# A change to a kernel

A Trainium2 kernel in raw Bass. Each change is traced through the code before it is run; then its result is given, and at the end why.

## The inputs

From the reference program:

~~~python
D_MODEL = 1024
BATCH = 1
SEQ = 512
DEPTH = 1
MIX_WIDTH = D_MODEL
MLSTM_WIDTH = D_MODEL // 2
MLSTM_HEADS = 4
MLSTM_HEAD_DIM = MLSTM_WIDTH // MLSTM_HEADS
CHUNK = 64
CONV_WIDTH = 4
POOL_WIDTH = MIX_WIDTH - MLSTM_WIDTH
POOL_WINDOWS = (2, 4, 8, 16)
POOL_GROUP = POOL_WIDTH // len(POOL_WINDOWS)
N_IN = 4 * MLSTM_WIDTH + 2 * MLSTM_HEADS + POOL_WIDTH
MEM_LEN = 256
XATTN_HEADS = 4
XATTN_HEAD_DIM = D_MODEL // XATTN_HEADS
N_EXPERTS = 16
N_GROUPS = 4
EXPERTS_PER_GROUP = N_EXPERTS // N_GROUPS
TOP_K = 2
D_EXPERT = D_MODEL // 4
MOE_BLOCK = 128
DEEPNORM_ALPHA = (2 * DEPTH) ** 0.25
DEEPNORM_BETA = (8 * DEPTH) ** -0.25
LN_EPS = 1e-5
GRID_W = 64
CTX_LEN = 256
N_MIXERS = 3
HY_ORDER = 2
HY_FILTER_WIDTH = 64
HY_EMB_DIM = 33
HY_INNER_MLPS = 2
HY_DECAY_TARGET = 1e-2
HY_SHORT_DECAY_PCT = 0.3
HY_LONG_DECAY_PCT = 1.5
RW_HEAD_DIM = 64
RW_HEADS = D_MODEL // RW_HEAD_DIM
RW_DECAY_LORA = max(32, int(round(1.8 * D_MODEL ** 0.5 / 32)) * 32)
RW_GN_EPS = 64e-5
def setup_inputs(seed=0):
    out = dict(first_inputs(seed))
    for name, value in second_inputs(seed + 1).items():
        if name != "x":
            out[name + "_2"] = value
    return out
def setup_inputs(seed=0):
    import zlib
    import numpy as np
    out = dict(_drawn_inputs(seed))
    spreads = {}
    factors = {'b_i': 64.0,
     'head_norm_g': 4.231,
     'router_bias': 2.877,
     'ln_moe_b': 2.857,
     'hy_b_in_2': 3.639,
     'hy_conv_b_2': 3.456,
     'hy_f_b1_2': 2.795,
     'hy_f_freq_2': 8.0,
     'hy_b_out_2': 3.732,
     'pool_scale': 3.311}
    for name, (base, spread) in spreads.items():
        noise = np.random.default_rng([zlib.crc32(name.encode()), seed]).standard_normal(out[name].shape)
        drawn = base * np.exp(spread * noise) if base else spread * noise
        out[name] = __import__('jax').numpy.asarray(drawn.astype(out[name].dtype))
    for name, factor in factors.items():
        out[name] = (out[name] * factor).astype(out[name].dtype)
    return out
~~~

## The kernel

This version passes the check below. Parts that the changes do not touch are left out, as marked.

~~~python
from contextlib import ExitStack
import numpy as np
import concourse.bass as bass
from concourse import mybir
P = 128
D = 1024
KD = D // P
S = 512
ST = S // P
MEM = 256
HEADS = 4
DH = 128
# ... lines 13 to 26 left out
UNIT = 2048
COLS = UNIT // KD
RING = 5
# ... lines 30 to 32 left out
WHOLE = 12
# ... lines 34 to 39 left out
ALU = mybir.AluOpType
ACT = mybir.ActivationFunctionType
AX = mybir.AxisListType.X
STREAM = [("mod", 24), ("in", 10), ("mix", 4), ("xkv", 8), ("xq", 4), ("xo", 4), ("hyin", 12), ("hyout", 4)]
BASE = {}
_n = 0
for _name, _units in STREAM:
    BASE[_name] = _n
    _n += _units
UNITS = _n
HIGH = 4
MOE1_UNITS = 6 * PAIRS - 3
HYOUT_SLOT = [5, 0, 1, 4]
BY_SLOTS = [(0, 1), (4, 3)]
BACK_SLOT = 2
TURN = {name: BASE[name] - BASE["in"] for name, _ in STREAM[1:]}
HYIN_END = TURN["hyin"] + 12
IN_ORDER = (0, 1, 2, 3, 4, 5, 8, 9, 6, 7)
MOD_EARLY = 16
MOD_SUMS = 4
SPECTRUM_AT = [(2 * f + 1, 2 * f + 2) for f in range(6)] + [(13, 13), (14, 15)]
def starting_at(p):
    return [f for f, at in enumerate(SPECTRUM_AT) if at[0] == p]
def ending_at(p):
    return [f for f, at in enumerate(SPECTRUM_AT) if at[1] == p]
HY_FIRST = 3
def split_slot(n):
# ... lines 67 to 72 stand in the diff
    return 1 if p == PAIRS - 1 else 2
ROWS_BACK = 156
PADS = 3
ROOT_ROWS = ROWS_BACK + 2 * ST + 3 * KD + KD
TURN_OF = [0, 1, 12, 2, 8, 3, 13, 4, 9, 5, 14, 6, 10, 7, 11, 15]
FIRST_SPILL = min(p for p in range(PAIRS) if TURN_OF[p] >= NE // 2)
def first_up(p):
    return 0 if p == 0 else 6 * p - 2
VECS = [("conv", 32), ("head_g", 4), ("pool_scale", 4), ("ln_mix_g", 8), ("ln_mix_b", 8), ("ln_x_g", 8),
        ("ln_x_b", 8), ("ln_moe_g", 8), ("ln_moe_b", 8), ("mod_b", 48), ("ln_g2", 16), ("ln_b2", 16),
        ("hy_b_in", 24), ("hy_conv_w", 72), ("hy_conv_b", 24), ("hy_f_bias", 16), ("hy_b_out", 8), ("c", 8)]
VAT = {}
_n = 0
for _name, _units in VECS:
    VAT[_name] = _n
    _n += _units
NVEC = _n
TWO_PI = 6.283185307179586
PI_HI = 6.28125
PI_LO = TWO_PI - PI_HI
ROUND = 12582912.0
PI_IN = 3.1415925
QUARTERS = 4
QC = D // QUARTERS
CHUNKS = 2 * QUARTERS
HALF = S // 2
def folded_tables():
# ... lines 100 to 148 left out
class Count:
# ... lines 150 to 154 left out
    def inc(self, ins, by=1):
        ins.then_inc(self.sem, by)
        self.n += by
# ... lines 158 to 168 left out
def build(nc, ins, out):
    with ExitStack() as ctx:
# ... lines 171 to 179 left out
        ring = under("ring", [P, WHOLE, UNIT])
        w_low = [part(f"weights_low{r}", [P, UNIT]) for r in range(RING + 1)]
        w_high = [part(f"weights_high{r}", [P, UNIT]) for r in range(HIGH)]
# ... lines 183 to 217 left out
        tiny = sb("tiny", [P, 4, 8])
# ... lines 219 to 232 left out
        mod_in.append(ring[:, RING, :].rearrange("p (k n) -> p k n", k=KD))
# ... lines 234 to 256 left out
        k_out = ring[:, RING1, :].rearrange("p (a j n) -> p a j n", a=2, j=4)
        fw3 = ring[:, RING1 + 1, :]
        window = [ring[:, RING1 + 2, 1024 * b:1024 * b + 1024].rearrange("p (k n) -> p k n", k=ST) for b in range(2)]
# ... lines 260 to 295 left out
        picked = [ring[:, 0:2, :].rearrange("p a (t n) -> p (a t) n", n=D), region(4, 0, ST, D)]
# ... lines 297 to 307 left out
        pos_late, pos_early = [ring[:, RING + 1 - h, :].rearrange("p (k n) -> p k n", n=S // 2) for h in range(2)]
# ... lines 309 to 313 left out
        back_table = ring[:, BACK_SLOT, :].rearrange("p (m k n) -> p m k n", m=4, k=2)
        folded = [ring[:, 9, 1024 * b:1024 * b + 1024].rearrange("p (m a n) -> p m a n", m=2, a=2) for b in range(2)]
        zf_first = w_high[(HYIN_END - 4) % HIGH]
# ... lines 317 to 323 left out
        by_kc = [ring[:, BY_SLOTS[b][0], :].rearrange("p (j a n) -> p j a n", j=4, a=2) for b in range(2)]
        by_ks = [ring[:, BY_SLOTS[b][1], :].rearrange("p (j a n) -> p j a n", j=4, a=2) for b in range(2)]
        k_in = [ring[:, 6 + b, :].rearrange("p (a j n) -> p a j n", a=2, j=4) for b in range(2)]
# ... lines 327 to 344 left out
        def two_units(r):
            return ring[:, r:r + 2, :].rearrange("p a n -> p (a n)")
# ... lines 347 to 364 left out
        ln_stat = scratch[:, :, 0:P]
# ... lines 366 to 369 left out
        s_used = sem("units_used")
# ... lines 371 to 413 left out
        s_rstd = sem("rstd")
# ... lines 415 to 419 left out
        s_lnc = sem("ln_centred")
# ... lines 421 to 471 left out
        def _(sp):
            used = Count(s_used)
            turn = [0]
            arrived = s_arrived
            def load(src, columns=WIDE, held=None):
                slots = len(arrived)
                slot_ = turn[0] % slots
                if used.i is not None or turn[0] >= slots:
                    sp.wait_ge(s_used, used.at(1 - slots))
                dst = moe2_slot[slot_][:, 0:columns] if arrived is s_arrived2 else ring[:, slot_, :]
                if held is None:
                    sp.dma_start(dst, src).then_inc(arrived[slot_], 16)
                else:
                    sp.dma_start(dst, src, cond=held).then_inc(arrived[slot_], 16)
                used.n += 1
                turn[0] += 1
                return slot_
# ... lines 489 to 498 left out
            sp.dma_start(ring[:, 0, 0:half], ins["stream"][BASE["in"]][:, 0:half]).then_inc(s_first, 16)
            sp.dma_start(x[:, 2:4, :], ins["x"][:, 2:4, :]).then_inc(s_x[1], 16)
            sp.dma_start(ring[:, 0, half:UNIT], ins["stream"][BASE["in"]][:, half:UNIT]).then_inc(arrived[0], 16)
# ... lines 502 to 539 left out
            sp.wait_ge(s_used, used.at())
# ... lines 541 to 580 left out
            assert phase_a == TURN["hyin"] and phase_a % RING == 0
            last_up, last_down = MOE1_UNITS - 11, MOE1_UNITS - 7
            assert [(last_up + 2 + n) % RING1 for n in range(2)] == [HY_FIRST, HY_FIRST + 1]
            sp.wait_ge(s_used, TURN["hyin"] + last_up + 4)
            for u in range(2):
                sp.dma_start(ring[:, HY_FIRST + u, :], ins["stream"][BASE["hyin"] + u])\
# ... lines 587 to 590 left out
            sp.wait_ge(s_used, TURN["hyin"] + last_down + 2)
            sp.dma_start(pos_early, ins["pos"][:, :, S // 2:S]).then_inc(s_pos, 16)
            sp.wait_ge(s_used, used.at(-2))
# ... lines 594 to 597 left out
            for u in range(2, 12):
                load(ins["stream"][BASE["hyin"] + u])
# ... lines 600 to 602 left out
            def spectrum_in(i):
                order, q = i // QUARTERS, i % QUARTERS
                sp.dma_start(ring[:, 6 + i % 2, :].rearrange("p (r n) -> p r n", r=8),
                             ins["spectra"][2 * (q // 2) + order, :, :, QC * (q % 2):QC * (q % 2) + QC])\
                    .then_inc(s_kin[i % 2], 16)
            def hyout_in(u):
                sp.dma_start(ring[:, HYOUT_SLOT[u], :], ins["stream"][BASE["hyout"] + u]).then_inc(s_hyo[u], 16)
                used.n += 1
            sp.wait_ge(s_used, uses_through(HYIN_END - 2))
            sp.wait_ge(s_kst, 16 * CHUNKS)
            spectrum_in(0)
            sp.dma_start(ring[:, BACK_SLOT, :], back_const).then_inc(s_tab, 16)
            sp.wait_ge(s_used, uses_through(HYIN_END - 1))
# ... lines 616 to 627 left out
            with sp.Fori(0, NE // 2) as i:
                used.enter(i, 24)
                for name in ("w1", "w3"):
                    for k in range(KD // 2):
                        for e in range(2):
                            if name == "w1" and 2 * k + e in freed_by:
                                sp.wait_ge(s_used, uses_through(freed_by[2 * k + e]))
# ... lines 635 to 651 left out
        def _(pool):
# ... lines 653 to 716 left out
            for p in range(PAIRS):
                if p + 2 < PAIRS:
                    pool.wait_ge(s_used, TURN["hyin"] + first_up(p) + 1)
# ... lines 720 to 737 left out
            for i in range(CHUNKS):
# ... lines 739 to 744 left out
                pool.tensor_tensor(kc[:, :, 0, :], kc[:, :, 0, :], ks[:, :, 1, :], ALU.subtract).then_inc(s_k, 1)
# ... lines 746 to 752 left out
        def _(pe):
            bk_a = Banks(psum, [0, 1, 2, 3], s_ma, s_ea)
            bk_d = Banks(psum, [4, 5, 6, 7], s_md, s_ed)
            unit_no = Count(s_used)
# ... lines 757 to 763 left out
            def mm(o, lhs, rhs, start, stop, ends=None, tr=False):
# ... lines 765 to 768 left out
                if ends is not None:
                    ends.filled.inc(ins_)
# ... lines 771 to 779 left out
            def unit():
                slots = len(arrived)
                slot_ = turn[0] % slots
                turns = turn[0] // slots + 1
                v = 16 * turns if unit_no.i is None else unit_no.i * (16 * unit_no.per // slots) + 16 * turns
                pe.wait_ge(arrived[slot_], v)
                turn[0] += 1
                unit_no.n += 1
                return moe2_slot[slot_] if arrived is s_arrived2 else ring[:, slot_, :]
            def used():
                owed.append(s_used)
            def enter(i, rounds, per_units, per_a, per_d):
                unit_no.enter(i, per_units)
                bk_a.filled.enter(i, per_a)
                bk_d.filled.enter(i, per_d)
                return turn[0], rounds
            def leave(entry):
                t0, rounds = entry
                for c_ in (unit_no, bk_a.filled, bk_d.filled):
                    c_.leave(rounds)
                turn[0] = t0 + unit_no.per * rounds
            low_parts = Count(s_wlo)
            tiles_split = [0]
            def split_unit(wait=True):
                n, slot_ = low_parts.n, split_slot(low_parts.n)
                if wait:
                    pe.wait_ge(s_wlo, low_parts.at(1))
# ... lines 807 to 813 stand in the diff
                mm(o, lhs[1], rhs[0], False, stop, ends if stop else None)
            def project(units, high, low, b, n=S, fresh=0, halves=False, busy=0, then=lambda u: None,
                        ahead=lambda u, j: None):
                for u in range(units):
                    if u == 0 and fresh:
                        w = split_unit(not halves)
                        o = [begin(b), begin_next(b)]
                        keep_busy(o[0], busy)
                        for k in range(KD):
                            if halves and k == 0:
                                pe.wait_ge(s_fwlo, 1)
                            if halves and k == KD // 2:
                                pe.wait_ge(s_wlo, low_parts.n)
                            if k < fresh:
                                tiles_split[0] += 1
                                pe.wait_ge(s_flo, tiles_split[0])
                            for j in range(2):
                                at = slice(COLS * k + P * j, COLS * k + P * j + P)
                                product(o[j][:, 0:n], [w_[:, at] for w_ in w], [high[:, k, :], low[:, k, :]],
                                        k == 0, k == KD - 1, b)
                        used()
                        then(u)
                        continue
                    w = split_unit()
                    for j in range(COLS // P):
                        ahead(u, j)
                        o = begin(b)
# ... lines 841 to 867 left out
            ln_no = [0]
# ... lines 869 to 881 left out
            def along_rows(stat, ready=lambda: None, first=0):
                o = begin(bk_d)
                keep_busy(o, first)
                ready()
                for t in range(ST):
                    pick = ident[:, 32 * t:32 * t + 1].broadcast_to([P, P])
                    mm(o[:, P * t:P * t + P], pick, stat, True, True, bk_d if t == ST - 1 else None)
            def layer_norm(src, sq, ready, means=token_means):
                means(src, ready)
                read(bk_d)
                along_rows(ln_stat[:, 0, :])
                token_means(sq, lambda k: pe.wait_ge(s_lnq, KD * ln_no[0] + k + 1), 4, 1)
                ln_no[0] += 1
                along_rows(ln_stat[:, 1, :], lambda: pe.wait_ge(s_rstd, HEADS + ln_no[0]), 6)
# ... lines 896 to 1029 left out
            def after_values(u):
                if u == 0:
                    pe.wait_ge(s_rstd, HEADS + ln_no[0])
                    along_rows(ln_stat[:, 1, :])
# ... lines 1034 to 1037 left out
            along_rows(ln_stat[:, 0, :])
            project(4, mem_high, mem_low, bk_a, MEM, fresh=2)
            token_means(region(5), lambda k: pe.wait_ge(s_lnq, k + 1))
            ln_no[0] += 1
# ... lines 1042 to 1268 left out
                    for j in range(4):
                        n = 4 * half + j
                        mm(o[:, P * j:P * j + P], x_tok[:, t, P * n:P * n + P], ident[:], True, True,
                           bk_a if j == 3 else None, tr=True)
            def tile_sums(*sums):
                for k in range(KD):
                    for o, src, t in sums:
                        mm(o[32 * t:32 * t + 32, 0:P], mean_w[:, 0:32], src[:, k, P * t:P * t + P], k == 0,
                           k == KD - 1, bk_d if k == KD - 1 and t == ST - 1 else None)
            def means_of(t):
                if t < 2:
                    pe.wait_ge(s_px, t + 1)
                else:
                    pe.wait_ge(s_rowe, 2 * (t - 1))
                return means_o, x, t
            def squares_of(t):
                pe.wait_ge(s_lnq, KD * ln_no[0] + 2 * t + 2)
                return squares_o, region(2), t
            for t in range(ST - 1):
                rows_turned(t, begin_next(bk_d))
            means_o, squares_o = begin(bk_d), begin_next(bk_d)
            pe.wait_ge(s_ed, bk_d.filled.at(3 - len(bk_d.banks)))
            rows_turned(ST - 1, bk_d.bank(2))
            tile_sums(means_of(0), means_of(1))
            tile_sums(squares_of(0), means_of(2))
            tile_sums(squares_of(1), means_of(ST - 1))
            tile_sums(squares_of(2), squares_of(ST - 1))
# ... lines 1296 to 1302 stand in the diff
            bk_f = bk_d
            def fold_turned(i):
                pe.wait_ge(s_fold, i + 1)
                for a in range(2):
                    o = begin(bk_t)
                    for k in range(2):
                        for m in range(2):
                            mm(o[:, QC * k + P * m:QC * k + P * m + P], folded[i % 2][:, m, a, P * k:P * k + P],
                               ident[:], True, True, bk_t if k == 1 and m == 1 else None, tr=True)
            def forward(i):
                pe.wait_ge(s_te, 2 * i + 2)
                for j in range(4):
                    o = begin(bk_f)
                    odd, r = j // 2, j % 2
                    for cs in range(2):
                        part = odd ^ cs
                        for k in range(2):
                            product(o[:, QC * cs:QC * cs + QC],
                                    [f[:, 2 * cs + odd, k, P * r:P * r + P] for f in fold_table],
                                    [z[:, part, k, :] for z in z_parts(i)],
                                    k == 0, k == 1, bk_f if cs == 1 else None)
            def inverse(i):
                pe.wait_ge(s_k, 2 * i + 2)
                c, s_ = by_kc[i % 2], by_ks[i % 2]
                for m in range(2):
                    o = begin(bk_i)
                    for pq in range(2):
# ... lines 1330 to 1360 left out
            along_rows(ln_stat[:, 0, :])
            keep_busy(begin(bk_a), 4)
            sums = [begin(bk_d), begin_next(bk_d)]
            for k in range(KD + 1):
                if k < KD:
                    pe.wait_ge(s_lnc, KD * ln_no[0] + k + 1)
# ... lines 1367 to 1369 left out
                if k:
                    pe.wait_ge(s_lnq, KD * ln_no[0] + k)
# ... lines 1372 to 1374 left out
            ln_no[0] += 1
# ... lines 1376 to 1383 left out
            pe.wait_ge(s_rstd, HEADS + ln_no[0])
            for t in range(ST):
                pick = ident[:, 32 * t:32 * t + 1].broadcast_to([P, P])
                mm(o[:, P * t:P * t + P], pick, ln_stat[:, 1, :], True, True, bk_a if t == ST - 1 else None)
# ... lines 1388 to 1490 left out
            for k in range(KD + 1):
                for n, (src, done) in enumerate(((x, k), (region(3), k - 1))):
# ... lines 1493 to 1496 left out
                    else:
                        pe.wait_ge(s_lnq, KD * ln_no[0] + done + 1)
                    for t in range(ST):
                        last = done == KD - 1 and t == ST - 1
                        mm(stats[n][32 * t:32 * t + 32, 0:P], mean_w[:, 0:32], src[:, done, P * t:P * t + P],
                           done == 0, done == KD - 1, bk_a if last else None)
            ln_no[0] += 1
            along_rows(ln_stat[:, 0, :], lambda: pe.wait_ge(s_row, 4))
            along_rows(ln_stat[:, 1, :], lambda: pe.wait_ge(s_rstd, HEADS + ln_no[0] + 2), 9)
        @block.scalar
        def _(act):
            bk = Banks(psum, [0, 1, 2, 3], s_ma, s_ea)
            step = Count(s_astep)
            inv_var = [0]
            ln_no = [0]
            def take():
                act.wait_ge(s_ma, bk.filled.at(1))
                o = bk.bank()
                bk.filled.n += 1
                return o
            def empty(o, dst, func=ACT.Identity, **more):
                bk.emptied.inc(act.activation(dst, o, func, **more))
            def let_go(o):
                bk.emptied.inc(act.activation(tiny[0:1, 0, 7:8], o[0:1, 0:1], ACT.Copy))
            high_parts = Count(s_whi)
            def split(units=1):
                for _ in range(units):
                    n = high_parts.n
                    if n < HYIN_END:
                        act.wait_ge(s_arrived[split_slot(n)], 16 * (n // RING + 1))
# ... lines 1527 to 1534 stand in the diff
                for k in range(KD):
                    act.wait_ge(s_lnc, KD * ln_no[0] + k + 1)
                    act.activation(sq[:, k, :], cen[:, k, :], ACT.Square).then_inc(s_lnq, 1)
                act.activation(tiny[0:1, 0, 6:7], zero[0:1, :], ACT.Sqrt)
                yield
                rstd(ln_stat[:, 1, :], ln_stat[:, 1, :])
                yield
                scale_out(cen, gain, shift, dst, parted, then)
            def scale_out(cen, gain, shift, dst, parted=False, then=lambda k: None):
                for k in range(KD):
                    act.wait_ge(s_lnm, KD * ln_no[0] + k + 1)
                    act.activation(dst[:, k, :], cen[:, k, :], ACT.Identity, bias=shift(k), scale=gain(k))\
                       .then_inc(s_lno, 1)
                    if parted:
                        high(f_high[:, k, :], cen[:, k, :], ACT.Identity, bias=shift(k), scale=gain(k))
                    then(k)
                ln_no[0] += 1
            def rstd(dst, src):
                inv_var[0] += 1
                act.wait_ge(s_rv, inv_var[0])
                act.activation(dst, src, ACT.Sqrt).then_inc(s_rstd, 1)
            def whole(steps):
                for _ in steps:
                    pass
            def modulation(first):
                empty(take()[:, 0:4], modc[:, 2 * first:2 * first + 4])
            def modulation_products(u):
                b = modulation_slot(u)
                act.wait_ge(s_min[b], 16 * modulation_use(u))
                for k in range(KD):
                    ins_ = act.activation(mod_in[b][:, k], mod_in[b][:, k], ACT.Copy, scale=csil[:, k:k + 1])
# ... lines 1566 to 1568 left out
            act.activation(tiny[0:1, 0, 6:7], zero[0:1, :], ACT.Copy)
# ... lines 1570 to 1574 left out
            act.activation(w_high[0][:, 0:half], ring[:, 0, 0:half], ACT.Copy).then_inc(s_fwhi, 1)
# ... lines 1576 to 1579 left out
            high_parts.inc(act.activation(w_high[0][:, half:UNIT], ring[:, 0, half:UNIT], ACT.Copy))
# ... lines 1581 to 1605 left out
            def values_out(u, t):
# ... lines 1607 to 1609 left out
                bk.emptied.inc(ins_)
# ... lines 1611 to 1615 left out
            step.inc(act.activation(rows[2], rows[2], ACT.Exp, scale=-1.0))
# ... lines 1617 to 1770 left out
                                  y_last[CAP * n:CAP * n + CAP, 0:512]).then_inc(s_yst[p % 2], 16)
            def spectrum_out(f, odd):
                if f and not odd:
                    act.wait_ge(s_kst, 16 * f)
                for j in range(2 * odd, 2 * odd + 2):
                    empty(take().rearrange("p (a n) -> p a n", a=2), k_out[:, :, j, :])
                if odd and f + 1 < CHUNKS:
                    act.wait_ge(s_ea, bk.emptied.at())
                    q, order = f // 2, f % 2
                    act.dma_start(ins["spectra"][2 * (q // 2) + order, :, :, QC * (q % 2):QC * (q % 2) + QC],
                                  k_out.rearrange("p a j n -> p (a j) n")).then_inc(s_kst, 16)
            silu_of(0)
            for p in range(1, PAIRS - 1):
                if p == 1:
                    hidden_out(0)
                silu_of(p)
                for f in starting_at(p):
                    act.wait_ge(s_folds, 2 * f + 2)
                    act.activation(tap_parts[0], tap_fold, ACT.Copy).then_inc(s_tfh, 1)
                block_out(p - 1)
                hidden_out(p)
                for f, (first, second) in enumerate(SPECTRUM_AT):
                    for odd, at in enumerate((first, second)):
                        if at == p and p < PAIRS - 2:
                            spectrum_out(f, odd)
            silu_of(PAIRS - 1)
            act.wait_ge(s_used, TURN["hyin"] + MOE1_UNITS - 3)
# ... lines 1798 to 1803 stand in the diff
                o = take()
                if n == PADS - 1:
                    bk.emptied.inc(act.activation(tiny[0:1, 0, 7:8], o[0:1, 0:1], ACT.Copy), PADS)
            act.activation(tiny[0:1, 0, 6:7], zero[0:1, :], ACT.Sqrt)
            act.wait_ge(s_pos, 16)
            for k in range(KD):
                ins_ = act.activation(pos_early[:, k, :], pos_early[:, k, :], ACT.Identity, bias=vcol("ln_moe_b", k))
            ins_.then_inc(s_posb, 1)
            def normal_rows(t):
                over, shift = row_stat(t, 14), row_stat(t, 15)
                act.wait_ge(s_rowv, t + 1)
                step.inc(act.activation(over, over, ACT.Sqrt))
                act.wait_ge(s_astep, step.at())
                step.inc(act.activation(shift, shift, ACT.Copy, scale=over))
                act.wait_ge(s_astep, step.at())
                act.activation(x_tok[:, t, :], x_tok[:, t, :], ACT.Identity, bias=shift, scale=over).then_inc(s_rown, 1)
            def rows_out(t, half):
                o = take()
                for n in range(4):
                    k = 4 * half + n
                    ins_ = act.activation(x[:, k, P * t:P * t + P], o[:, P * n:P * n + P], ACT.Identity,
                                          bias=vcol("ln_moe_b", k), scale=vcol("ln_moe_g", k))
                return ins_
            def squares_of(t):
                for half in range(2):
                    if t >= 2:
                        act.wait_ge(s_rowe, 2 * (t - 2) + half + 1)
                    elif half == 0:
                        act.wait_ge(s_px, t + 1)
                    tiles = slice(4 * half, 4 * half + 4)
                    act.activation(region(2)[:, tiles, P * t:P * t + P], x[:, tiles, P * t:P * t + P], ACT.Square)\
                        .then_inc(s_lnq, 1)
            normal_rows(0)
            for t in range(2):
                normal_rows(t + 1)
                for half in range(2):
                    bk.emptied.inc(rows_out(t, half))
            normal_rows(ST - 1)
            bk.filled.n += 4
            f = CHUNKS - 1
            act.dma_start(ins["spectra"][2 * (f // 4) + f % 2, :, :, QC * (f // 2 % 2):QC * (f // 2 % 2) + QC],
                          k_out.rearrange("p a j n -> p (a j) n")).then_inc(s_kst, 16)
            squares_of(0)
            squares_of(1)
            squares_of(2)
            squares_of(ST - 1)
            bk.emptied.inc(act.activation(tiny[0:1, 0, 7:8], zero[0:1, :], ACT.Copy), 4)
# ... lines 1851 to 1857 stand in the diff
                    act.activation(z_parts(i)[0][:, a], psum[:, a, :].rearrange("p (k n) -> p k n", k=2), ACT.Copy)\
                        .then_inc(s_bhi, 1)
            for n in range(3 * KD):
                if n == 3 * KD - 1:
                    high_of_fold(0)
                o = take()
                if n >= 2:
                    act.wait_ge(s_uc, n - 1)
                empty(o, hy_row[:, n % 2, :], bias=vcol("hy_b_in", n))
                if n % 2 == 1 and n < 2 * 9:
                    split()
            for i in range(CHUNKS + 1):
                if i + 1 < CHUNKS:
                    high_of_fold(i + 1)
                if i:
                    order, q = (i - 1) // QUARTERS, (i - 1) % QUARTERS
                    act.wait_ge(s_fold, i)
                    for m in range(2 * q, 2 * q + 2):
                        z = u_hy[0][:, m, :]
                        act.activation(z, z, ACT.Copy, scale=z_gain[:, 8 * order + m:8 * order + m + 1]).then_inc(s_zb, 1)
                    if i == CHUNKS - 2:
                        split()
                    if i == CHUNKS:
                        act.wait_ge(s_tf, 2 * CHUNKS)
                        split()
                    if order:
                        act.wait_ge(s_z1, i)
# ... lines 1885 to 1891 left out
            for k in range(KD):
                act.wait_ge(s_lnc, KD * ln_no[0] + k + 1)
                act.activation(region(5)[:, k, :], region(2)[:, k, :], ACT.Square).then_inc(s_lnq, 1)
            act.activation(tiny[0:1, 0, 6:7], zero[0:1, :], ACT.Sqrt)
            rstd(ln_stat[:, 1, :], ln_stat[:, 1, :])
# ... lines 1897 to 1902 left out
            for k in range(KD):
                act.wait_ge(s_lnm, KD * ln_no[0] + k + 1)
                act.activation(x[:, k, :], region(2)[:, k, :], ACT.Identity, bias=vcol("ln_b2", k),
                               scale=vcol("ln_g2", k)).then_inc(s_lno, 1)
            ln_no[0] += 1
# ... lines 1908 to 1928 left out
            rstd(ln_stat[:, 1, :], ln_stat[:, 1, :])
            for k in range(KD):
                act.wait_ge(s_lnm, KD * ln_no[0] + k + 1)
# ... lines 1932 to 1934 left out
        def _(dve):
# ... lines 1936 to 1938 left out
            ln_no = [0]
# ... lines 1940 to 1944 left out
            def done(ins_):
                bk.emptied.inc(ins_)
            def let_go(o):
                done(dve.tensor_copy(tiny[0:1, 1, 7:8], o[0:1, 0:1]))
            def after_bank():
                dve.wait_ge(s_ed, bk.emptied.at())
            def do(ins_):
                step.inc(ins_)
            def after():
                dve.wait_ge(s_step, step.at())
            def tt(dst, a, b, op):
                return dve.tensor_tensor(dst, a, b, op)
            def ts(dst, a, s1, op0, s2=None, op1=None):
                if op1 is None:
                    return dve.tensor_scalar(dst, a, s1, None, op0)
                return dve.tensor_scalar(dst, a, s1, s2, op0, op1)
            def stt(dst, a, scal, b, op0, op1):
                return dve.scalar_tensor_tensor(out=dst, in0=a, scalar=scal, in1=b, op0=op0, op1=op1)
            def inverse_var(o, dst, scale, eps):
                done(ts(dst, o, scale, ALU.mult, eps, ALU.add))
                after_bank()
                dve.reciprocal(dst, dst).then_inc(s_rv, 1)
                inv_var[0] += 1
                dve.wait_ge(s_rstd, inv_var[0])
            low_parts = Count(s_wlo)
            tiles_split = [0]
            banks_split = Count(s_bhi)
            def split(units=1):
                for _ in range(units):
# ... lines 1974 to 1980 stand in the diff
                banks_split.n += 1
                o = b.bank()
                b.filled.n += 1
                b.emptied.inc(tt(dst, o[:, 0:n], high.bitcast(F32), ALU.subtract))
            def low(dst, src, high):
                tiles_split[0] += 1
                dve.wait_ge(s_fhi, tiles_split[0])
                tt(dst, src, high.bitcast(F32), ALU.subtract).then_inc(s_flo, 1)
            def layer_norm(src, cen, eps=LN_EPS, between=lambda: None, inside=lambda: None, low_out=None):
                done(dve.tensor_copy(ln_stat[:, 0, :], take()[:, 0:P]))
                o = take()
                for k in range(KD):
                    tt(cen[:, k, :], src[:, k, :], o, ALU.subtract).then_inc(s_lnc, 1)
                let_go(o)
                between()
                inv_var[0] += 1
                done(ts(ln_stat[:, 1, :], take()[:, 0:P], eps, ALU.add))
                after_bank()
                dve.reciprocal(ln_stat[:, 1, :], ln_stat[:, 1, :]).then_inc(s_rv, 1)
                inside()
                o = take()
                for k in range(KD + 2):
                    if k < KD:
                        tt(cen[:, k, :], cen[:, k, :], o, ALU.mult).then_inc(s_lnm, 1)
                    if k == KD - 1:
                        let_go(o)
                    if k >= 2 and low_out is not None:
                        low_out(k - 2)
                ln_no[0] += 1
# ... lines 2010 to 2014 left out
            tt(w_low[0][:, 0:half], ring[:, 0, 0:half], w_high[0][:, 0:half].bitcast(F32), ALU.subtract)\
# ... lines 2016 to 2018 left out
            dve.wait_ge(s_whi, low_parts.at(1))
            low_parts.inc(tt(w_low[0][:, half:UNIT], ring[:, 0, half:UNIT], w_high[0][:, half:UNIT].bitcast(F32),
                             ALU.subtract))
# ... lines 2022 to 2025 left out
            def gates_first():
# ... lines 2027 to 2029 left out
                after_bank()
                stt(rows[2], rows[1], -1.0, rows[1], ALU.mult, ALU.max).then_inc(s_gb, 1)
            def gates_rest():
                dve.wait_ge(s_gl, 1)
                do(stt(rows[1], rows[1], 0.0, rows[2], ALU.min, ALU.subtract))
# ... lines 2035 to 2037 left out
                tt(rows[0], rows[0], rows[3], ALU.subtract).then_inc(s_row, 1)
# ... lines 2039 to 2056 left out
            def network(n):
# ... lines 2058 to 2061 left out
                after_bank()
                do(ts(r, a, 1.0 / TWO_PI, ALU.mult, ROUND, ALU.add))
                after()
                do(ts(r, r, ROUND, ALU.subtract))
# ... lines 2066 to 2092 left out
            for g in range(4):
# ... lines 2094 to 2102 left out
                do(stt(pooled[:, g, :], cur[:, 16:528], 1.0 / POOLW[g], u_pad[:, 16:528], ALU.mult, ALU.subtract))
                do(tt(route[:, 0, 0:16], cur[:, 16:32], pool16[:, g, :], ALU.mult))
                after()
                tt(pooled[:, g, 0:16], route[:, 0, 0:16], u_pad[:, 16:32], ALU.subtract).then_inc(s_pool, 1)
# ... lines 2107 to 2136 left out
            def scale(h):
# ... lines 2138 to 2147 left out
                dve.wait_ge(s_rstd, inv_var[0])
# ... lines 2149 to 2184 left out
            after_bank()
# ... lines 2186 to 2198 left out
            def shifted(h):
                if h >= 2:
                    dve.wait_ge(s_pread, h - 1)
                for t in range(ST):
# ... lines 2203 to 2205 left out
                    done(ts(p_exps[h % 2][:, t, :], o[:, 0:MEM], soft(h, t, 0), ALU.subtract))
# ... lines 2207 to 2223 left out
            after_bank()
# ... lines 2225 to 2319 left out
            do(tt(high_at, ends_at, spilled, ALU.subtract))
# ... lines 2321 to 2323 left out
            do(tt(shift, first64[:], high_at, ALU.subtract))
# ... lines 2325 to 2330 left out
            after_bank()
# ... lines 2332 to 2343 left out
            do(ts(upper, upper, ROUND, ALU.subtract))
# ... lines 2345 to 2362 left out
            after_bank()
# ... lines 2364 to 2377 left out
            def filter_low(f):
                dve.wait_ge(s_tfh, f + 1)
                tt(tap_parts[1], tap_fold, tap_parts[0].bitcast(F32), ALU.subtract).then_inc(s_tfl, 1)
# ... lines 2381 to 2386 left out
            def filter_taps(f):
# ... lines 2388 to 2394 left out
                after_bank()
                dve.memset(tiny[0:1, 0, 5:6], 0.0).then_inc(s_tapw, 1)
            def filter_folds(f):
                fwd, bwd = both_taps[:, :, 0, :], both_taps[:, :, 1, :]
                tt(even_odd[:, 0], fwd, bwd, ALU.add).then_inc(s_eo, 1)
                tt(even_odd[:, 1], fwd, bwd, ALU.subtract).then_inc(s_eo, 1)
                dve.wait_ge(s_eo, 2 * f + 2)
                tt(tap_fold[:, 1], even_odd[:, :, 0:2, :], even_odd[:, :, 2:4, :], ALU.subtract).then_inc(s_folds, 1)
# ... lines 2403 to 2412 left out
            def router_parts():
# ... lines 2414 to 2416 left out
                after_bank()
                do(ts(bias, bias, route[:, 5, 1:2], ALU.subtract))
# ... lines 2419 to 2431 left out
            def router_summed():
                done(dve.tensor_copy(route[:, 5, 8:57], take()[:, 0:49]))
                after_bank()
# ... lines 2435 to 2457 left out
            for p in range(PAIRS):
# ... lines 2459 to 2461 left out
                if p < PAIRS - 1:
                    up_part, at = o[:, FE:2 * FE], slice(0, P)
                else:
                    up_part, at = o[CAP:P, 0:FE], slice(CAP, P)
                tt(hid[at, p % 2, :], up_part, silu1[at, p % 2, :], ALU.mult).then_inc(s_hid, 1)
                dve.wait_ge(s_hid, p + 1)
                let_go(o)
                if p == PAIRS - 1:
                    split()
                for f in starting_at(p):
                    filter_low(f)
                if 0 < p < PAIRS - 1:
                    block_turned(p + 1)
                for f in starting_at(p):
                    filter_size(f)
                if p == 1:
                    dve.wait_ge(s_xrow, 16 * ST)
                    do(ts(x_tok, x_tok, ALPHA, ALU.mult))
                for f in ending_at(p):
                    filter_sums(f)
                    if f + 1 < CHUNKS:
                        filter_taps(f + 1)
                        filter_folds(f + 1)
                if p == 3:
                    bias_sum()
                if p == 4:
                    router_parts()
# ... lines 2489 to 2494 stand in the diff
            after()
            do(tt(z_gain[:], z_gain[:], filt_rn[:], ALU.add))
            after()
            do(dve.reciprocal(filt_rn[:], z_gain[:]))
            after()
            do(ts(minus_rn[:], filt_rn[:], -1.0, ALU.mult))
            do(tt(z_gain[:], tap0[:], filt_rn[:], ALU.mult))
            after()
            f_at = VAT["hy_f_bias"]
            do(tt(z_gain[:], z_gain[:], vec[:, f_at:f_at + 16], ALU.add))
            after()
            router_tables()
            for t in range(ST):
                dve.wait_ge(s_back[t][0], 16)
                do(stt(x_tok[:, t, :], picked[0][:, t, :], gate_of[:, 0, t:t + 1], x_tok[:, t, :], ALU.mult, ALU.add))
                after()
                dve.wait_ge(s_back[t][1], 16)
                stt(x_tok[:, t, :], picked[1][:, t, :], gate_of[:, 1, t:t + 1], x_tok[:, t, :], ALU.mult, ALU.add)\
                    .then_inc(s_cmb, 1)
                dve.wait_ge(s_cmb, t + 1)
                for half in range(2):
                    do(dve.bn_stats(row_stat(t, 6 * half, 6), x_tok[:, t, 512 * half:512 * half + 512]))
                after()
                do(dve.bn_aggr(row_stat(t, 12, 2), row_stat(t, 0, 12)))
                after()
                do(ts(row_stat(t, 15), row_stat(t, 12), -1.0, ALU.mult))
                do(ts(row_stat(t, 14), row_stat(t, 13), LN_EPS, ALU.add))
# ... lines 2522 to 2524 left out
                dve.wait_ge(s_ma, ROWS_BACK + 2 * t + half + 1)
                o = psum[:, (2 * t + half) % 4, :]
                for n in range(4):
                    k = 4 * half + n
                    ins_ = stt(x[:, k, P * t:P * t + P], o[:, P * n:P * n + P], vcol("ln_moe_g", k),
                               pos_early[:, k, P * (t - 2):P * (t - 2) + P], ALU.mult, ALU.add)
                ins_.then_inc(s_rowe, 1)
            assert ROWS_BACK % 4 == 0
            dve.wait_ge(s_posb, 1)
            for t in range(2, ST):
                for half in range(2):
                    rows_out(t, half)
            def low_h2(k):
                dve.wait_ge(s_lno, 2 * KD + k + 1)
                low(h2_low[:, k, :], h2[:, k, :], f_high[:, k, :])
            means, over, square = ln_stat[:, 0, :], ln_stat[:, 1, :], scratch[:, 0, P:2 * P]
            done(dve.tensor_copy(means, take()[:, 0:P]))
            after_bank()
            do(tt(square, means, means, ALU.mult))
            o = take()
            after()
            done(stt(over, o[:, 0:P], MOD_EPS, square, ALU.add, ALU.subtract))
            after_bank()
            dve.reciprocal(over, over).then_inc(s_rv, 1)
            inv_var[0] += 1
            dve.wait_ge(s_px, 2)
# ... lines 2551 to 2557 stand in the diff
                if k >= 2:
                    low_h2(k - 2)
                if k < KD:
                    if k == 0:
# ... lines 2562 to 2576 stand in the diff
                if i >= 2:
                    dve.wait_ge(s_tf, 2 * (i - 1))
                do(tt(folded[i % 2][:, :, 0, :], early, late, ALU.add))
                tt(folded[i % 2][:, :, 1, :], early, late, ALU.subtract).then_inc(s_fold, 1)
            def low_of_fold(i):
                high_, low_ = z_parts(i)
                for a in range(2):
                    dve.wait_ge(s_bhi, 2 * i + a + 1)
                    dve.tensor_tensor(low_[:, a], psum[:, a, :].rearrange("p (k n) -> p k n", k=2),
                                      high_[:, a].bitcast(F32), ALU.subtract).then_inc(s_te, 1)
            def conv_row(n):
                dst = u_hy[n // KD][:, n % KD, :]
                dve.wait_ge(s_ea, note["u_hy"] + n + 1)
                row = hy_row[:, n % 2, :]
                do(ts(dst, row, vcol("hy_conv_w", 24 + n), ALU.mult, vcol("hy_conv_b", n), ALU.add))
                after()
                do(stt(dst[:, 1:S], row[:, 0:S - 1], vcol("hy_conv_w", n), dst[:, 1:S], ALU.mult, ALU.add))
                after()
                stt(dst[:, 0:S - 1], row[:, 1:S], vcol("hy_conv_w", 48 + n), dst[:, 0:S - 1], ALU.mult, ALU.add)\
                    .then_inc(s_uc, 1)
            for n in range(3 * KD - 1):
                conv_row(n)
                if n % 2 == 1 and n < 2 * 9:
                    split()
                if n == 3 * KD - 3:
                    dve.wait_ge(s_uc, KD)
                    dve.wait_ge(s_used, uses_through(HYIN_END - 3))
# ... lines 2604 to 2607 left out
            def times_spectrum(i):
# ... lines 2609 to 2616 left out
                after_bank()
# ... lines 2618 to 2674 left out
            done(dve.tensor_copy(ln_stat[:, 0, :], take()[:, 0:P]))
            o = take()
            for k in range(KD):
                tt(region(2)[:, k, :], region(2)[:, k, :], o, ALU.subtract).then_inc(s_lnc, 1)
            let_go(o)
            ln_no[0] += 1
            done(dve.tensor_copy(token_sums[0], take()[:, 0:P]))
            o = take()
            do(ts(ln_stat[:, 1, :], o[:, 0:P], LN_EPS, ALU.add))
            done(dve.tensor_copy(token_sums[1], o[:, 0:P]))
            after()
            dve.reciprocal(ln_stat[:, 1, :], ln_stat[:, 1, :]).then_inc(s_rv, 1)
# ... lines 2687 to 2691 left out
            after_bank()
# ... lines 2693 to 2702 left out
            do(tt(spare, of_q[:, :, 1], spare, ALU.subtract))
            dve.wait_ge(s_rstd, inv_var[0])
# ... lines 2705 to 2721 left out
            do(tt(l3, l3, work, ALU.subtract))
            dve.wait_ge(s_rstd, inv_var[0])
# ... lines 2724 to 2731 left out
            tt(l3, l3, per_expert(largest), ALU.subtract).then_inc(s_r0, 1)
# ... lines 2733 to 2740 left out
            after_bank()
# ... lines 2742 to 2753 left out
            after_bank()
# ... lines 2755 to 2791 left out
            after_bank()
            n = note["stats"]
            first, second = [psum[:, (n + i) % 4, 0:P] for i in range(2)]
            means, over, square = ln_stat[:, 0, :], ln_stat[:, 1, :], scratch[:, 0, P:2 * P]
# ... lines 2796 to 2801 left out
            do(stt(over, second, LN_EPS, square, ALU.add, ALU.subtract))
# ... lines 2803 to 2805 left out
            for k in range(KD):
                tt(region(2)[:, k, :], x[:, k, :], o, ALU.subtract).then_inc(s_lnc, 1)
            dve.wait_ge(s_lnc, KD * ln_no[0] + KD)
# ... lines 2809 to 2851 left out
def _layout(a):
# ... lines 2853 to 2865 left out
    parts = {
        "mod": slabs(a["mod_w_2"][0]), "in": slabs(np.concatenate([w_in[:, :m], w_in[:, m + 8:]], 1)),
        "mix": slabs(a["w_mix_out"][0]), "xkv": slabs(a["w_xkv"][0]), "xq": slabs(a["w_xq"][0]),
        "xo": slabs(a["w_xo"][0]), "hyin": slabs(a["hy_w_in_2"][0]),
# ... lines 2870 to 2895 left out
def kernel(**inputs):
# ... lines 2897 to 2903 left out
    ins = {name[3:]: nc.dram_tensor(name, v.shape, F32, kind="ExternalInput").ap() for name, v in arrays.items()}
    ins["spectra"] = nc.dram_tensor("in_spectra", (4, P, 8, 512), F32, kind="Internal").ap()
# ... lines 2906 to 2910 left out
~~~

## The check

Each version is built for the chip and then run in the instruction-level simulator with its race detector on. The run must end, and the outputs must be finite and agree with the reference within bounds. A version can fail by a data race, a semaphore race, a deadlock, NaN or inf, wrong values, a read of memory that it has not written, or a refusal by the build. The simulator fills memory that was never written with NaN and refuses most reads of bytes that still belong to an earlier tile.

## Change 1, to the kernel above

~~~diff
--- before.py
+++ after.py
@@ -67,6 +67,10 @@
     if n < TURN["hyin"]:
         return n % RING
     return (n + HY_FIRST) % RING if n < HYIN_END else HYOUT_SLOT[n - HYIN_END]
+def high_slot(n):
+    return {TURN["hyin"] + 1: 1, TURN["hyin"] + 3: 3}.get(n, n % HIGH)
+def high_before(n):
+    return TURN["hyin"] + 3 if n == TURN["hyin"] + 5 else n - HIGH
 def uses_through(u):
     return u + 1 + (MOE1_UNITS if u >= TURN["hyin"] else 0)
 def experts_of(p):
@@ -807,7 +811,7 @@
                 low_parts.n += 1
                 turn[0] += 1
                 unit_no.n += 1
-                return w_high[n % HIGH][:], w_low[slot_][:]
+                return w_high[high_slot(n)][:], w_low[slot_][:]
             def product(o, lhs, rhs, start, stop, ends):
                 mm(o, lhs[0], rhs[0], start, False)
                 mm(o, lhs[0], rhs[1], False, False)
@@ -1296,7 +1300,7 @@
             ln_no[0] += 1
             pe.wait_ge(s_ed, bk_d.filled.at(-1))
             along_rows(ln_stat[:, 0, :])
-            along_rows(ln_stat[:, 1, :], lambda: pe.wait_ge(s_rstd, HEADS + ln_no[0]), 6)
+            along_rows(ln_stat[:, 1, :], lambda: pe.wait_ge(s_rstd, HEADS + ln_no[0]), 2)
             note["u_hy"] = bk_a.filled.n
             bk_t = Banks(psum, [0, 1], s_tf, s_te)
             bk_i = Banks(psum, [2, 3], s_if, s_ie)
@@ -1527,8 +1531,8 @@
                     else:
                         act.wait_ge(s_hyo[n - HYIN_END], 16)
                     if n >= HIGH:
-                        act.wait_ge(s_used, uses_through(n - HIGH))
-                    high_parts.inc(act.activation(w_high[n % HIGH][:], ring[:, split_slot(n), :], ACT.Copy))
+                        act.wait_ge(s_used, uses_through(high_before(n)))
+                    high_parts.inc(act.activation(w_high[high_slot(n)][:], ring[:, split_slot(n), :], ACT.Copy))
             def high(dst, src, func=ACT.Copy, **more):
                 act.activation(dst, src, func, **more).then_inc(s_fhi, 1)
             def layer_norm(cen, sq, gain, shift, dst, parted=False, then=lambda k: None):
@@ -1798,6 +1802,7 @@
             split()
             block_out(PAIRS - 2, lambda: hidden_out(PAIRS - 1))
             last_block_out(PAIRS - 1)
+            split()
             for odd in range(2):
                 spectrum_out(CHUNKS - 1, odd)
             for n in range(PADS):
@@ -1851,7 +1856,7 @@
             rstd(ln_stat[:, 1, :], ln_stat[:, 1, :])
             scale_out(region(1), lambda k: modp[:, 8 + k:9 + k], lambda k: modc[:, k:k + 1], h2, True)
             act.wait_ge(s_kst, 16 * CHUNKS)
-            split(2)
+            split()
             def high_of_fold(i):
                 for a in range(2):
                     act.wait_ge(s_tf, 2 * i + a + 1)
@@ -1974,7 +1979,7 @@
                     n = low_parts.n
                     slot_ = split_slot(n)
                     dve.wait_ge(s_whi, low_parts.at(1))
-                    low_parts.inc(tt(w_low[slot_][:], ring[:, slot_, :], w_high[n % HIGH][:].bitcast(F32),
+                    low_parts.inc(tt(w_low[slot_][:], ring[:, slot_, :], w_high[high_slot(n)][:].bitcast(F32),
                                      ALU.subtract))
             def low_of_bank(b, dst, high, n=S):
                 dve.wait_ge(s_bhi, banks_split.at(1))
@@ -2489,6 +2494,7 @@
                 if p == 6:
                     router_summed()
                     columns_paired()
+            split()
             after()
             after_bank()
             do(stt(z_gain[:], tap0[:], -1.0, tap0[:], ALU.mult, ALU.max))
@@ -2551,7 +2557,7 @@
             dve.wait_ge(s_rowe, 4)
             centre = take()
             cen = region(1)
-            for k in range(KD // 2):
+            for k in range(2):
                 tt(cen[:, k, :], x[:, k, :], centre, ALU.subtract).then_inc(s_lnc, 1)
             spread = None
             for k in range(KD + 2):
@@ -2562,15 +2568,14 @@
                         spread = take()
                     dve.wait_ge(s_lnc, KD * ln_no[0] + k + 1)
                     tt(cen[:, k, :], cen[:, k, :], spread, ALU.mult).then_inc(s_lnm, 1)
-                if k + KD // 2 < KD:
-                    n = k + KD // 2
-                    tt(cen[:, n, :], x[:, n, :], centre, ALU.subtract).then_inc(s_lnc, 1)
-                if k == KD // 2 - 1:
+                if k + 2 < KD:
+                    tt(cen[:, k + 2, :], x[:, k + 2, :], centre, ALU.subtract).then_inc(s_lnc, 1)
+                if k == KD - 3:
                     let_go(centre)
                 if k == KD - 1:
                     let_go(spread)
             ln_no[0] += 1
-            split(2)
+            split()
             def fold(i):
                 z = u_hy[0][:, 2 * (i % QUARTERS):2 * (i % QUARTERS) + 2, :]
                 early, late = z[:, :, 0:HALF], z[:, :, :HALF - 1:-1]
~~~

### Trace

1. The diff, hunk by hunk.
- New `high_slot` and `high_before`: which `w_high` buffer a unit's high part takes, and which earlier unit must be used first.
- `split_unit`: PE reads `w_high[high_slot(n)]`.
- `along_rows` for the inverse root: `keep_busy` count 6 becomes 2, one `bk_d` bank.
- ACT `split`: the wait on `s_used` and the destination follow the new functions.
- ACT: a `split()` added after `last_block_out(PAIRS - 1)`; `split(2)` after `s_kst` becomes `split()`.
- DVE `split`: reads `w_high[high_slot(n)]`.
- DVE: `split()` added after the `PAIRS` loop; later `split(2)` becomes `split()`.
- DVE centring loop: look-ahead 4 becomes 2, `centre` released at `k == KD - 3`; touches `region(1)`, `s_lnc`, `s_lnm`, `s_ed`.

2. Unit numbers. `BASE["in"]` is 24 and `BASE["hyin"]` is 54, so `TURN["hyin"]` = 30 and `HYIN_END` = 42. High slots after the change: 30 → 2, 31 → 1, 32 → 0, 33 → 3, 34 → 2, 35 → 3, 36 → 0, 37 → 1, 38 → 2. Only 31 and 33 move; units 42 to 45 keep `n % HIGH`. All three users (ACT write, DVE read, PE read) call the same function. The names agree.

3. Is a high buffer overwritten while still wanted?
- Unit 31 takes buffer 1, last held by 29. `high_before(31)` is 27, so its wait is only 28 and does not cover 29. But ACT has already passed `act.wait_ge(s_used, TURN["hyin"] + MOE1_UNITS - 3)`, a value far beyond 30, so 29 was used.
- Unit 33 takes buffer 3, last held by 27, and waits for 29.
- Unit 35 takes buffer 3, held by 33. `high_before(35)` = 33, `uses_through(33)` = 34 + `MOE1_UNITS`. Correct holder.
- Unit 37 takes buffer 1, held by 31, and waits for 33. PE uses units in order, so 31 is done.
- Unit 36 waits for 32 and unit 38 for 34, their own holders.
DVE's read of a high part comes before PE's use, because PE waits on `s_wlo`. Each overwrite is ordered.

4. Low buffers. `w_low[split_slot(n)]` goes 30 → 3, 31 → 4, 32 → 0, 33 → 1, 34 → 2, 35 → 3, 36 → 4. Unit 35 overwrites 30's low part; DVE waits on `s_whi`, which ACT raised after 33 was used. Unit 36 overwrites 31's after 32 was used. These hold.

5. Does the stricter wait for unit 35 deadlock? Splits in the `3 * KD` loop come at odd `n` below 18, nine of them. Before the loop units 30, 31 and 32 are split: one in the MoE tail, one added, one after `s_kst`. So n=1 splits 33, n=3 splits 34, n=5 splits 35, n=17 splits 41. The total is unchanged.
At n=5 ACT has emptied outputs 0 to 5, that is units 30 to 32. PE's unit 33 fills outputs 6 and 7; with four banks these need 2 and 3 emptied, already true. Its low part comes from DVE at n=1, which needs only earlier outputs.
If `owed` attaches the increment to the next matmul, that is output 8 of unit 34, needing output 4 emptied and the split from n=3. Both exist. PE passes 33 with no help from ACT's stalled instruction, so no cycle forms.
Unit 36 at n=7 waits for 32, and 37 at n=9 for 33: both behind PE's reach.

6. The new early split of 31. ACT waits `s_arrived[4] >= 16 * (31 // 5 + 1)` = 112. The SP block loads units 30 and 31 into ring slots 3 and 4 after `TURN["hyin"] + last_up + 4`, ahead of `pos_early`; no wait on a later ACT or DVE event is printed before them. `picked` uses ring 0 and 1, `pos_early` ring 5, `pos_late` ring 6, `k_out` ring `RING1`. Since 84 % `RING1` must be 3, `RING1` is 9. None is slot 4. Slot 4 is refilled by unit 36, whose load needs used units. The source bytes hold.

7. Was the wait on `s_kst` needed for unit 31? It guards the store from `k_out` in ring 9, which `folded` later reuses. The split of 31 reads ring 4 and writes `w_high[1]`, so that wait does not protect it. It stands before the first fold in any case.

8. DVE's added `split()` waits for `s_whi` 32 units. ACT reaches that after `block_out(14)`, `hidden_out(15)` and `last_block_out(15)`. DVE has by then published `s_hid` for p=15, released its bank, split unit 30 and run `filter_sums(7)`. Could ACT need something DVE does later? The printed items DVE delays are `z_gain`, `router_tables` and the combine, which belong after the blocks. Nothing printed feeds back. The following `after()` and `after_bank()` wait on other counters, so they are unaffected.

9. Whose bytes lie under `w_high[1]` and `w_low[4]` at the new time? The buffers come from `part(...)`, and the layout beside them, as well as `tap_parts`, `both_taps` and the late MoE buffers, stands in lines left out. `zf_first` is `w_high[2]`. Why buffer 3 is avoided for unit 31 is not printed, though it suggests another tenant of buffer 3; unit 33 writes it only in the conv loop, later than unit 31 formerly did. This stays open, with no printed line showing a clash.

10. Centring loop. Before it, k=0 and 1 are centred. Trip 0 waits for `s_lnc` base+1, scales 0, centres 2. Trip 2 waits for base+3: tile 2 came in trip 0. Trip 5 waits for base+6, centres 7, and then `k == KD - 3` releases `centre`: after its last reader. Trips 6 and 7 wait for base+7 and base+8, issued in trips 4 and 5. Trip 7 releases `spread`; trips 8 and 9 run only `low_h2`. Eight centres, eight scales, two releases in the same order. The explicit `s_lnc` wait matters, since the Trainium skill (VectorE: DVE Perf Modes) states that the drain does not make a same-engine read-after-write safe; each scale has that wait.

11. Does the later release of `centre` block PE? `spread` lies in the next of four `bk_d` banks. PE waited `filled.at(-1)` before `centre`, so earlier banks are free, and `spread` does not wait on `centre`. Formerly too the release came after `spread` was taken. No cycle.

12. `keep_busy` 2 instead of 6. It lands in the same bank ahead of the real products, which start with `start=True` over each 128-column piece. Its body is not printed; the argument is a count, and `mm`'s fill increments come only with `ends`. The values are unaffected.

13. Weighing. Counts, slots, holders and bank turns all close. The riskiest new access is ACT's early write of `w_high[1]` for unit 31 (with DVE's `w_low[4]`); against its PE predecessor it is closed by the wait on `TURN["hyin"] + MOE1_UNITS - 3`, while aliasing with unprinted buffers remains a residual risk of a data race. The forecast is a pass.

Verdict before the run: it passes the check (chance of passing: 77 in 100).

### Result

The version failed with a data race.

~~~text
RaceCondition: Single-core race (core 0)
WRITE(tiny) without proper synchronization with prior op WRITE(tiny) which is DVE instruction #689, but this WRITE is only synchronized with DVE instructions through #688.
Prior Instruction I-11064 : DVE TensorCopy out=[dt.float32@tiny_set+15:[[32, 1], [1, 1]]] in=[dt.float32@psum_set+3584:[[4096, 1], [1, 1]]]  update:S[dve_emptied]++1
Current Instruction I-11075 : DVE TensorCopy out=[dt.float32@tiny_set+15:[[32, 1], [1, 1]]] in=[dt.float32@psum_set+2048:[[4096, 1], [1, 1]]]  update:S[dve_emptied]++1
~~~

## Trying a fix

Both instructions are DVE copies by `let_go` into `tiny[0:1, 1, 7:8]` (offset 15). I-11064 reads PSUM bank 7, `centre`; I-11075 reads bank 4, `spread`. The earlier write is #689, but the later is ordered only through #688. Moving `centre`'s release to `k == KD - 3` set this off: trip 5 issues multiply 5, centring 7 (#688), then the release. Trip 7's `s_lnc` wait reaches centring 7; `low_h2(5)` depends, through `s_lno`, on multiply 5. Neither covers the release. Formerly it stood in trip 3, so multiply 5's `s_lnm` ordered it. The repair must wait for the first copy's own `s_ed` increment. `after_bank()` before `let_go(spread)` does that; releasing `centre` earlier would free its bank before its last reader.

~~~diff
--- before.py
+++ after.py
@@ -2574,4 +2574,5 @@
                     let_go(centre)
                 if k == KD - 1:
+                    after_bank()
                     let_go(spread)
             ln_no[0] += 1
~~~

`bk.emptied.at()` then includes the release of `centre`, so the wait on `s_ed` orders the second write to `tiny` after the first. It waits only on an increment DVE has already issued, so it closes no cycle and changes no count. The remaining risk lies later: units 33 onwards in their moved high buffers, which the stopped run may not have reached. Their holders close on the printed lines, so a pass is likely. Chance of passing: 84 in 100.

The patched version passed the check.

The run confirms that the wait on `s_ed` removes the reported race, and that the units from 33 onwards pass; of these only unit 33 has a moved high buffer, not all of them as the try says. The patched version was not run on a chip. The patch cures the fault for the check and keeps the whole change. The try says that the repair must wait for the first copy's own `s_ed` increment, which is too strict: a wait that covers a later DVE instruction, such as multiply 6 by its `s_lnm`, would order the two writes too. An `after_bank()` placed earlier, after `let_go(centre)`, would order the same two writes.

## Why change 1 failed

The deciding rule comes from the message: the checker orders two such writes on one engine only through an explicit drain or a wait that covers the earlier write, by its own increment or by that of a later compute instruction of the same engine. Before the change, the wait on `s_lno` in `low_h2` gave that cover, by way of ACT. A chip is unlikely to be harmed (not run): no printed line reads that word, and the Trainium skill calls the VectorE queue strict FIFO.

On a chip. Only the checker objects to this; by the code and the pages no harm to the result on a chip follows (not run).

The trace in hindsight. Step 10 missed the fault. It says "Eight centres, eight scales, two releases in the same order" and checks only that the release follows `centre`'s last reader and that each scale has its `s_lnc` wait. Step 11 asks only whether the later release blocks PE. Neither looks at what a release writes: `let_go` is `dve.tensor_copy(tiny[0:1, 1, 7:8], o[0:1, 0:1])`, one fixed destination for both calls. The two releases do keep their order of issue, but issue order is not synchronisation, and step 10 itself cites the skill's warning that the drain is no fence for a read-after-write.

Step 13's "all close" covers counts, slots, holders and bank turns but not the order of the two releases' own writes, so its forecast of a pass is false. Its residual risk, aliasing of `w_high[1]`, is not what the message reports, and the patched version passes with that early split kept.

To carry over. When a VectorE instruction that writes a shared word, such as a bank release, is moved, check that some wait or explicit drain between it and the next write of that word on the engine covers it, a wait by its own increment or by that of a later compute instruction of the same engine, directly or through another engine.
